# A change to a kernel

A Trainium2 kernel in raw Bass. Each change is traced through the code before it is run; then its result is given, and at the end why.

## The inputs

From the reference program:

~~~python
D_MODEL = 1024
BATCH = 1
SEQ = 128
DEPTH = 2
DEC_BATCH = 1
DEC_SEQ = 512
PAST_LEN = 128
GRID_W = 64
N_HEADS = 8
N_KV_HEADS = 2
HEAD_DIM = 64
ROPE_AXIS_DIM = HEAD_DIM // 2
ROPE_THETA = 10000.0
Q_BLOCK = 128
D_ATTN = N_HEADS * HEAD_DIM
D_KV = N_KV_HEADS * HEAD_DIM
CHUNK = 128
N_SGU_GROUPS = 4
SGU_GROUP_DIM = 64
D_SGU = N_SGU_GROUPS * SGU_GROUP_DIM
CONV_WIDTH = 3
N_CONV_GROUPS = 4
D_CONV = 256
D_MIX = D_ATTN + D_SGU + D_CONV
D_IN = D_ATTN + 2 * D_KV + 2 * D_SGU + 3 * D_CONV
N_EXPERT_GROUPS = 4
EXPERTS_PER_GROUP = 4
N_EXPERTS = N_EXPERT_GROUPS * EXPERTS_PER_GROUP
TOP_K_IN_GROUP = 2
D_EXPERT = 256
EPS = 1e-6
kernel_name = 'hybrid_diffusion_parallel_heads_step'
_drawn_inputs = setup_inputs
def setup_inputs(seed: int = 0) -> dict:
    key = jax.random.key(seed)
    ks = jax.random.split(key, 32)
    f32 = jnp.float32
    def nrm(k, shape, scale):
        return jax.random.normal(k, shape, f32) * scale
    def gain(k, shape):
        return 1.0 + 0.02 * jax.random.normal(k, shape, f32)
    D = D_MODEL
    return {
        'x_prompt': nrm(ks[0], (BATCH, SEQ, D), 1.0),
        'x_sample': nrm(ks[1], (DEC_BATCH, DEC_SEQ, D), 1.0),
        'cache_k': nrm(ks[2], (DEC_BATCH, DEPTH, PAST_LEN, N_KV_HEADS, HEAD_DIM), 1.0),
        'cache_v': nrm(ks[3], (DEC_BATCH, DEPTH, PAST_LEN, N_KV_HEADS, HEAD_DIM), 0.5),
        'c': nrm(ks[4], (DEC_BATCH, D), 1.0),
        'c_ctx': nrm(ks[5], (D,), 1.0),
        'w_ada': nrm(ks[6], (DEPTH, D, 6 * D), 0.5 * D ** -0.5),
        'b_ada': nrm(ks[7], (DEPTH, 6 * D), 0.02),
        'norm1': gain(ks[8], (DEPTH, D)),
        'w_in': nrm(ks[9], (DEPTH, D, D_IN), D ** -0.5),
        'q_norm': gain(ks[10], (DEPTH, HEAD_DIM)),
        'k_norm': gain(ks[11], (DEPTH, HEAD_DIM)),
        'sgu_w': nrm(ks[12], (DEPTH, N_SGU_GROUPS, CHUNK, CHUNK), CHUNK ** -0.5),
        'sgu_b': gain(ks[13], (DEPTH, N_SGU_GROUPS, CHUNK)),
        'conv_w': nrm(ks[14], (DEPTH, CONV_WIDTH, D_CONV), CONV_WIDTH ** -0.5),
        'out_norm': gain(ks[15], (DEPTH, D_MIX)),
        'w_out': nrm(ks[16], (DEPTH, D_MIX, D), D_MIX ** -0.5),
        'norm2': gain(ks[17], (DEPTH, D)),
        'router_g_w': nrm(ks[18], (DEPTH, D, N_EXPERT_GROUPS), D ** -0.5),
        'router_g_b': nrm(ks[19], (DEPTH, N_EXPERT_GROUPS), 0.01),
        'router_e_w': nrm(ks[20], (DEPTH, N_EXPERT_GROUPS, D, EXPERTS_PER_GROUP), D ** -0.5),
        'router_e_b': nrm(ks[21], (DEPTH, N_EXPERT_GROUPS, EXPERTS_PER_GROUP), 0.01),
        'moe_w1': nrm(ks[22], (DEPTH, N_EXPERTS, D, D_EXPERT), D ** -0.5),
        'moe_w3': nrm(ks[23], (DEPTH, N_EXPERTS, D, D_EXPERT), D ** -0.5),
        'moe_w2': nrm(ks[24], (DEPTH, N_EXPERTS, D_EXPERT, D), D_EXPERT ** -0.5),
        'final_norm': gain(ks[25], (D,)),
    }
def setup_inputs(seed=0):
    import zlib
    import numpy as np
    out = dict(_drawn_inputs(seed))
    spreads = {}
    factors = {'cache_k': 3.337,
     'cache_v': 2.776,
     'norm1': 2.748,
     'q_norm': 8.0,
     'sgu_b': 8.0,
     'out_norm': 3.333,
     'norm2': 4.001,
     'router_g_b': 7.496,
     'router_e_b': 8.0,
     'final_norm': 2.801}
    for name, (base, spread) in spreads.items():
        noise = np.random.default_rng([zlib.crc32(name.encode()), seed]).standard_normal(out[name].shape)
        drawn = base * np.exp(spread * noise) if base else spread * noise
        out[name] = __import__('jax').numpy.asarray(drawn.astype(out[name].dtype))
    for name, factor in factors.items():
        out[name] = (out[name] * factor).astype(out[name].dtype)
    return out
~~~

## The kernel

This version passes the check below. Parts that the changes do not touch are left out, as marked.

~~~python
from contextlib import ExitStack
import concourse.bass as bass
from concourse import mybir
P = 128
D = 1024
DEPTH = 2
NT = 5
NLT = 4
CTX = 4
TOK = NT * P
KD = D // P
NH, NKV, HD = 8, 2, 64
D_IN = 2048
NG, NE, EPG = 4, 16, 4
F = 256
EPS = 1e-6
U = 2048
N = 512
RAWS = 4
HLS = 3
PAIRS = 2 * TOK
MINB = NE
MAXB = PAIRS // P + NE
LB = MAXB
NOROW = 8192
CACHE, CTXK = 4, 5
NKEY = 6
# ... lines 28 to 32 left out
ALU = mybir.AluOpType
ACT = mybir.ActivationFunctionType
X = mybir.AxisListType.X
STREAM, START = [("ada", 0, n) for n in range(8)], [0]
# ... lines 37 to 41 left out
POS = {u: i for i, u in enumerate(STREAM)}
PER_LAYER = {
# ... lines 44 to 47 left out
    "sq": 2 * NT, "ssqk": 2 * NT, "rqk": 2 * NT, "kv_raw": NT, "sv_raw": NT, "q_final": NT, "k_final": NT,
    "z_done": NT, "shifted": 64, "tap2": 1, "conv_done": 1, "sgT_psum": 1, "sgT_ready": 1, "sgu_psum": 4, "sgu_done": 4,
    "v_hi": NKV, "v_lo": NKV, "k_hi": NKV, "k_lo": NKV, "kT_psum": NKEY, "kk": NKEY,
    "q_hi": NT, "q_lo": NT, "qT_psum": 2 * NT, "qT": 2 * NT, "scores": NT * NH, "nmax": NT * NH, "prob": NT * NH,
    "pT_psum": NT * NH, "pT_hi": NT * NH, "pT_lo": NT * NH, "pv": NT * NH, "o_low": 2 * NT, "o_read": 2 * NT,
    "attn_done": 2 * NT, "ss3": 3 * NT, "rstd3": NT, "mrg_ready": 3 * NT, "mT_psum": KD, "mT_hi": 2 * KD, "mT_lo": 2 * KD,
    "gate1_row": 32, "scale2_row": 32, "shift2_row": 32, "gate2_row": 32, "oproj_psum": 2 * NT, "oproj": 2 * NT,
# ... lines 55 to 58 left out
def f32(ap):
    return ap.bitcast(F32)
def build(nc, I, O):
    with ExitStack() as ctx:
        def sb(name, shape, dt=F32):
            return ctx.enter_context(nc.sbuf_tensor(name, shape, dt))
        sems = {}
        def sem(name):
            if name not in sems:
                sems[name] = ctx.enter_context(nc.semaphore(name))
            return sems[name]
        modrow = [nc.dram_tensor(f"modrow{l}", [2, 6 * D], F32, kind="Internal").ap() for l in range(DEPTH)]
        h2s = [nc.dram_tensor(f"h2s{l}", [TOK, D], F32, kind="Internal").ap() for l in range(DEPTH)]
        ys = nc.dram_tensor("ys", [MAXB * P, D], F32, kind="Internal").ap()
# ... lines 73 to 84 left out
        misc = sb("misc", [P, 1280])
# ... lines 86 to 106 left out
        ps = ctx.enter_context(nc.psum_tensor("ps", [P, 8, 512], F32))
        actHk = actH[:, :].rearrange("p (k t) -> p k t", k=KD)
        actLk = actL[:, :].rearrange("p (k t) -> p k t", k=KD)
        kk = actH[:, 0:3072].rearrange("p (c n) -> p c n", c=4)
        pTH = actH[:, 3072:4352].rearrange("p (b n) -> p b n", b=2)
        pTL = actL[:, 3072:4352].rearrange("p (b n) -> p b n", b=2)
        vv = [t[:, 4352:5120].rearrange("p (j n) -> p j n", j=NKEY) for t in (actH, actL)]
# ... lines 114 to 131 left out
        zp = aux[:, 2560:3840].rearrange("p (t n) -> p t n", t=NT)
        zn = aux[:, 3840:5120].rearrange("p (t n) -> p t n", t=NT)
        sgT = pbuf[:, 1024:1536].rearrange("p (g q) -> p g q", g=4)
        junk3 = pool[:, 11776:12288]
# ... lines 136 to 149 left out
        def tmp(*shape, dt=F32):
            n = 1
            for s_ in shape:
                n *= s_
            if dt == BF16:
                n //= 2
            v = rt[:, used[0]:used[0] + n]
            used[0] += n
            v = v if dt == F32 else v.bitcast(dt)
            names = " ".join("abcd"[:len(shape)])
            return v if len(shape) == 1 else v.rearrange(f"p ({names}) -> p {names}", **dict(zip("abcd", shape)))
# ... lines 161 to 166 left out
        M = tmp(2, NT, NE)
# ... lines 168 to 175 left out
        s_raw = [sem(f"raw_loaded{i}") for i in range(RAWS)]
        flat = ps[:, :, :].rearrange("p b n -> p (b n)")
        ORDER = (CTX, 0, 1, 2, 3)
        W_AT = {32: 8, 35: 9, 38: 10}
        def ada_bank(g):
            return 6 if g < 4 else 7
        block = ctx.enter_context(nc.Block())
        def at(name, l, n):
            return l * PER_LAYER[name] + n
        def unit_used(eng, i):
            kind, l, n = STREAM[i]
            if kind == "ada":
                eng.wait_ge(sem("ada_read"), at("ada_read", l, n + 1))
            else:
                eng.wait_ge(sem("w_lo"), at("w_lo", l, n + 1))
        def unit_loaded(eng, kind, l, n):
            i = POS[kind, l, n]
            eng.wait_ge(s_raw[i % RAWS], 16 * (i // RAWS + 1))
        def w_read(eng, l, i):
            if i % 2 == 0:
                eng.wait_ge(sem("w_used"), at("w_used", l, i // 2 + 1))
            elif i < 8:
                eng.wait_ge(sem("proj"), at("proj", l, NT * (i // 2 + 1)))
            else:
                eng.wait_ge(sem("oproj_psum"), at("oproj_psum", l, NT * (i // 2 - 3)))
        @block.sync
        def _(sp):
# ... lines 203 to 207 left out
            def row(ap):
                return ap.partition_broadcast(P)
# ... lines 210 to 227 left out
            def load_taps(l):
                sp.wait_ge(sem("modc_psum"), at("modc_psum", l, 1))
                sp.wait_ge(sem("piece_done"), at("piece_done", l, 4))
                sp.dma_start(cw.rearrange("p w n -> p (w n)"), row(I["conv_w"][l].rearrange("w n -> (w n)"))
                             ).then_inc(sem("taps_loaded"), 16)
                sp.dma_start(sgw, I["sgu_w"][l].rearrange("g p q -> p g q")).then_inc(sem("taps_loaded"), 16)
            for l in range(DEPTH):
                for i in range(START[l], START[l + 1]):
                    kind, ll, n = STREAM[i]
                    if i == START[l] + (20 if l == 0 else 12):
# ... lines 238 to 241 left out
                        sp.dma_start(zp[0:1, 1:NLT, :], z[P - 1:P, 0:NLT - 1, :]).then_inc(sh, 16)
                        sp.dma_start(zn[0:P - 1, :, :], z[1:P, :, :]).then_inc(sh, 16)
                        sp.dma_start(zn[P - 1:P, 0:NLT - 1, :], z[0:1, 1:NLT, :]).then_inc(sh, 16)
                        sp.wait_ge(sem("k_final"), at("k_final", l, NT))
                        sp.dma_start(O["new_k"][0, l].rearrange("s h d -> s (h d)"), kv[:, CTXK, 0:P]).then_inc(sem("out_done"), 16)
# ... lines 247 to 274 left out
                def expert(b):
                    return sp.value_load(ctl[0:1, bass.ds(b + 1, 1)], min_val=0, max_val=NE - 1)
                def load_w13(u, b, e):
                    if b is not None:
                        b = b + first if isinstance(b + first, int) else sp.snap(b + first, min_val=1, max_val=DEPTH * MAXB)
                        sp.wait_ge(sem(f"m_lo{u}"), b)
                    for j, w in enumerate((w1, w3)):
                        sp.dma_start(
                            raw[:, u, :].rearrange("p (k j f) -> p k j f", k=4, j=2)[:, :, j, :],
                            w[bass.ds(e, 1), u * N:(u + 1) * N, :].rearrange("a (k p) f -> p (a k) f", p=P)
                        ).then_inc(sem(f"m_raw{u}"), 16)
                def load_w2(b, e):
                    if b is not None:
                        b = b + first if isinstance(b + first, int) else sp.snap(b + first, min_val=1, max_val=DEPTH * MAXB)
                        sp.wait_ge(sem("m_lo2"), b)
                    sp.dma_start(raw[:, 2, :].rearrange("p (k n) -> p k n", k=2),
                                 w2[bass.ds(e, 1), :, :].rearrange("a (k p) n -> p (a k) n", p=P)
                                 ).then_inc(sem("m_raw2"), 16)
                def store_block(b, parity):
                    row = sp.snap(b * P, min_val=0, max_val=(MAXB - 1) * P)
                    count = sp.snap(b + first + 2, min_val=2, max_val=DEPTH * MAXB)
                    sp.wait_ge(sem("m_ya"), count)
                    sp.wait_ge(sem("m_yd"), count)
                    sp.dma_start(ys[bass.ds(row, P), :], yo[parity]).then_inc(sem(f"m_ys{parity}"), 16)
                unit_used(sp, START[l + 1] - RAWS)
                load_w13(0, None, 0)
                unit_used(sp, START[l + 1] - RAWS + 1)
                load_w13(1, None, 0)
                unit_used(sp, START[l + 1] - RAWS + 2)
                load_w2(None, 0)
                if l + 1 < DEPTH:
                    sp.wait_ge(sem("choice"), at("choice", l, 1))
                    load_params(l + 1)
                sp.wait_ge(sem("ctl_ready"), at("ctl_ready", l, 1))
                if l == 0:
                    sp.wait_ge(sem("ys_filled"), 16 * (MAXB - MINB))
                h = sp.value_load(ctl[0:1, 0:1], min_val=MINB // 2 - 2, max_val=MAXB // 2 - 2) + 1
                e = sp.value_load(ctl[0:1, 2:3], min_val=0, max_val=NE - 1)
                e2 = sp.value_load(ctl[0:1, 3:4], min_val=0, max_val=NE - 1)
                load_w13(0, 1, e)
                load_w13(1, 1, e)
                load_w13(0, 2, e2)
                with sp.Fori(0, h - 1) as pair:
                    for parity in range(2):
                        b = pair * 2 + 2 + parity
                        load_w2(b - 1, expert(b - 1))
                        load_w13(1, b, expert(b))
                        load_w13(0, b + 1, expert(b + 1))
                        store_block(b - 2, parity)
                load_w2(h * 2 - 1, expert(h * 2 - 1))
                load_w13(1, h * 2, expert(h * 2))
                load_w13(0, h * 2 + 1, expert(h * 2 + 1))
                store_block(h * 2 - 2, 0)
                load_w2(h * 2, expert(h * 2))
                load_w13(1, h * 2 + 1, expert(h * 2 + 1))
                store_block(h * 2 - 1, 1)
                load_w2(h * 2 + 1, expert(h * 2 + 1))
                if l + 1 < DEPTH:
                    load_taps(l + 1)
                store_block(h * 2, 0)
                store_block(h * 2 + 1, 1)
                first = first + h * 2 + 2
            for t in range(NT):
                sp.wait_ge(sem("y_final"), t + 1)
                dst = O["y_sample"][0, t * P:(t + 1) * P, :] if t < CTX else O["y_prompt"][0]
                sp.dma_start(dst, x[:, t, :]).then_inc(sem("y_out"), 16)
            sp.wait_ge(sem("y_out"), 16 * NT)
        @block.gpsimd
        def _(pl):
            pl.dma_start(ident[:, :], I["k_ident"]).then_inc(sem("ident_loaded"), 16)
            pl.dma_start(iota[:, :], I["k_iota"]).then_inc(sem("consts_loaded"), 16)
            pl.dma_start(pcon[:, :], I["k_pcon"]).then_inc(sem("consts_loaded"), 16)
            pl.dma_start(rt[:, 0:P], I["k_upper"]).then_inc(sem("consts_loaded"), 16)
            for l in range(DEPTH):
                pl.dma_start(cols[:, KD * (1 + l):KD * (2 + l)], I["norm1"][l].rearrange("(k p) -> p k", p=P),
                             allow_slow_non_contiguous=True).then_inc(sem("norm1_loaded"), 16)
            pl.dma_start(bias0, I["b_ada"][0, 0:4 * N].partition_broadcast(2)).then_inc(sem("bias0_in"), 16)
            pl.memset(nhalf[:, :], -0.5).then_inc(sem("nhalf_set"), 1)
            pl.wait_ge(sem("nhalf_set"), 1)
            steps = [0]
            def link(ins):
                steps[0] += 1
                ins.then_inc(sem("pool_step"), 1)
                pl.wait_ge(sem("pool_step"), steps[0])
            def rstd(src, dst, n, width, ready, count, done):
                pl.wait_ge(ready, count)
                link(pl.tensor_scalar(dst, src, 1.0 / width, EPS, ALU.mult, ALU.add))
                pl.tensor_tensor(dst, dst, nhalf[:, 0:n], ALU.pow).then_inc(done, 1)
            def row(ap):
                return ap.partition_broadcast(P)
            def bias_in(l, g):
                if l or g > 4:
                    pl.wait_ge(sem("piece_done"), at("piece_done", l, g))
                pl.dma_start(bpiece, I["b_ada"][l, g * N:(g + 1) * N].partition_broadcast(2)).then_inc(sem("bias_in"), 16)
            def rstd1(l):
                for t in range(NT):
                    rstd(stat[:, t:t + 1], stat[:, 8 + t:9 + t], 1, D, sem("ss1"), at("ss1", l, t + 1), sem("rstd1"))
            rstd1(0)
            first = pairs = 0
            for l in range(DEPTH):
                pl.wait_ge(sem("hT_psum"), at("hT_psum", l, KD))
                pl.memset(zp[:, :, :], 0.0).then_inc(sem("zpn_zero"), 1)
                pl.memset(zn[:, :, :], 0.0).then_inc(sem("zpn_zero"), 1)
                for i in range(2 * NT):
                    n = NH if i < NT else NKV
                    rstd(stat[:, 16:16 + n], stat[:, 24:24 + n], n, HD, sem("ssqk"), at("ssqk", l, i + 1), sem("rqk"))
                pl.wait_ge(sem("shifted"), at("shifted", l, 64))
                pl.wait_ge(sem("taps_loaded"), at("taps_loaded", l, 32))
                tap = lambda w: cw[:, w, :].unsqueeze(1).to_broadcast([P, NT, 256])
                link(pl.tensor_tensor(zp[:, :, :], zp[:, :, :], tap(0), ALU.mult))
                link(pl.tensor_tensor(z[:, :, :], z[:, :, :], tap(1), ALU.mult))
                link(pl.tensor_tensor(z[:, :, :], z[:, :, :], zp[:, :, :], ALU.add))
                link(pl.tensor_tensor(zn[:, :, :], zn[:, :, :], tap(2), ALU.mult))
                link(pl.tensor_tensor(z[:, :, :], z[:, :, :], zn[:, :, :], ALU.add))
                pl.tensor_tensor(mrg[:, :, 768:], mrg[:, :, 768:], z[:, :, :], ALU.mult).then_inc(sem("conv_done"), 1)
                pl.wait_ge(sem("conv_done"), at("conv_done", l, 1))
                pl.wait_ge(sem("sgu_done"), at("sgu_done", l, 4))
                def branch_stats(t):
                    pl.wait_ge(sem("ss3"), at("ss3", l, 3 * t + 3))
                    c = 32 + 3 * t
                    link(pl.tensor_scalar(stat[:, c:c + 1], stat[:, c:c + 1], 1.0 / 512, EPS, ALU.mult, ALU.add))
                    link(pl.tensor_scalar(stat[:, c + 1:c + 3], stat[:, c + 1:c + 3], 1.0 / 256, EPS, ALU.mult, ALU.add))
                    pl.tensor_tensor(stat[:, c + 16:c + 19], stat[:, c:c + 3], nhalf[:, 0:3], ALU.pow).then_inc(sem("rstd3"), 1)
                for g in range(4, 12):
                    bias_in(l, g)
                    if g in (6, 8, 10):
                        branch_stats(g // 2 - 3)
                    pl.wait_ge(sem("piece_done"), at("piece_done", l, g + 1))
                    pl.dma_start(modrow[l][:, g * N:(g + 1) * N], piece).then_inc(sem("piece_out"), 16)
                pl.dma_start(h2T.rearrange("p k n -> p (k n)"), row(I["norm2"][l])).then_inc(sem("norm2_row"), 16)
                pl.wait_ge(sem("piece_out"), at("piece_out", l, 128))
                for c in range(2):
                    pl.dma_start(grow[:, c, :], row(modrow[l][c, 2 * D:3 * D])).then_inc(sem("gate1_row"), 16)
                    pl.dma_start(arow[:, c, :], row(modrow[l][c, 4 * D:5 * D])).then_inc(sem("scale2_row"), 16)
                branch_stats(3)
                branch_stats(4)
                pl.wait_ge(sem("mT_psum"), at("mT_psum", l, KD))
                for c in range(2):
                    pl.dma_start(srow[:, c, :], row(modrow[l][c, 3 * D:4 * D])).then_inc(sem("shift2_row"), 16)
                if l == DEPTH - 1:
                    pl.dma_start(frow, row(I["final_norm"])).then_inc(sem("final_row"), 16)
                if l + 1 < DEPTH:
                    bias_in(l + 1, 0)
                for i in range(2 * NT):
                    nb, t = divmod(i, NT)
                    xs = x[:, t, nb * N:(nb + 1) * N]
                    pl.wait_ge(sem("oproj"), at("oproj", l, i + 1))
                    pl.tensor_tensor(xs, xs, otmp[:, i % 4, :], ALU.add).then_inc(sem("x_attn"), 1)
                for t in range(NT):
                    rstd(stat[:, t:t + 1], stat[:, 8 + t:9 + t], 1, D, sem("ss2"), at("ss2", l, t + 1), sem("rstd2"))
                    if l + 1 < DEPTH and t == 2:
                        bias_in(l + 1, 1)
                for c in range(2):
                    pl.dma_start(grow[:, c, :], row(modrow[l][c, 5 * D:6 * D])).then_inc(sem("gate2_row"), 16)
                if l + 1 < DEPTH:
                    bias_in(l + 1, 2)
                    bias_in(l + 1, 3)
                pl.wait_ge(sem("list_psum"), at("list_psum", l, 1))
                pl.memset(xg[:, 1, :], 0.0).then_inc(sem("xg_zero"), 1)
                pl.wait_ge(sem("xg_zero"), at("xg_zero", l, 1))
                def take_idx(b, parity):
                    pl.tensor_copy(idxc[:, parity:parity + 1], idxs[:, bass.ds(b, 1)]).then_inc(sem("m_idx"), 1)
                    pl.wait_ge(sem("m_idx"), b + first + 1)
                    pl.sem_inc(sem("pool_passed"), 1)
                def gather(parity):
                    pl.indirect_dma_start(xg[:, parity, :], None, h2s[l], bass.IndirectOffsetOnAxis(idxc[:, parity:parity + 1], 0),
                                          bounds_check=TOK - 1, oob_is_err=False).then_inc(sem(f"m_g{parity}"), 16)
                pl.wait_ge(sem("ctl_ready"), at("ctl_ready", l, 1))
                for p_ in range(2):
                    pl.wait_ge(sem(f"h2_stored{p_}"), at(f"h2_stored{p_}", l + 1, 0))
                h = pl.value_load(ctl[0:1, 0:1], min_val=MINB // 2 - 2, max_val=MAXB // 2 - 2) + 1
                for parity in range(2):
                    take_idx(parity, parity)
                    gather(parity)
                with pl.Fori(0, h) as pair:
                    for parity in range(2):
                        b = pair * 2 + parity
                        pl.wait_ge(sem(f"m_g{parity}"), (pair + pairs) * 16 + 16)
                        pl.sem_inc(sem("pool_passed"), 1)
                        take_idx(b + 2, parity)
                        pl.wait_ge(sem("m_tx"), (b + first) * 2 + 2)
                        pl.sem_inc(sem("pool_passed"), 1)
                        gather(parity)
                first, pairs = first + h * 2 + 2, pairs + h + 1
                for parity in range(2):
                    pl.wait_ge(sem(f"m_ys{parity}"), pairs * 16 + 16)
                    pl.sem_inc(sem("pool_passed"), 1)
                for t in range(NT):
                    for c, y in enumerate((y1[t], y2[t])):
                        pl.indirect_dma_start(y, None, ys, bass.IndirectOffsetOnAxis(slot[:, c * NT + t:c * NT + t + 1], 0)
                                              ).then_inc(sem(f"y_in{t}"), 16)
                rstd1(l + 1)
        @block.scalar
        def _(act):
            steps = [0]
            def link(ins):
                steps[0] += 1
                ins.then_inc(sem("act_step"), 1)
                act.wait_ge(sem("act_step"), steps[0])
            act.wait_ge(sem("c_loaded"), 32)
            act.activation(csil[:, :, :], csil[:, :, :], ACT.Silu).then_inc(sem("c_silu"), 1)
            def norm1_square(l, t):
                act.activation(y2[t], x[:, t, :], ACT.Square, accum_out=stat[:, t:t + 1]).then_inc(sem("ss1"), 1)
            def norm1_scale(l, t):
                if l < DEPTH:
                    act.wait_ge(sem("rstd1"), at("rstd1", l, t + 1))
                    act.activation(xr[t], x[:, t, :], ACT.Identity, scale=stat[:, 8 + t:9 + t]).then_inc(sem("xr_ready"), 1)
            for t in range(NT):
                act.wait_ge(sem(f"x_loaded{t}"), 16)
                norm1_square(0, t)
            for t in range(NT):
                norm1_scale(0, t)
            first = pairs = 0
            for l in range(DEPTH):
                def split_hi(i):
                    unit_loaded(act, "w", l, i)
                    if i >= HLS:
                        w_read(act, l, i - HLS)
                    act.activation(wH[:, i % HLS, :], raw[:, POS["w", l, i] % RAWS, :], ACT.Copy).then_inc(sem("w_hi"), 1)
                split_hi(0)
                for k in range(KD):
                    act.wait_ge(sem("hT_psum"), at("hT_psum", l, k + 1))
                    if k == 0:
                        act.wait_ge(sem("a1_ready"), at("a1_ready", l, 1))
                    if k >= 2:
                        act.wait_ge(sem("h_lo"), at("h_lo", l, k - 1))
                    act.activation(hf[:, k % 2, 0:512], ps[:, 5 + 2 * (k % 2), :], ACT.Identity,
                                   bias=modc[:, k, 0:1], scale=modc[:, KD + k, 0:1]).then_inc(sem("h_full"), 1)
                    act.activation(hf[:, k % 2, 512:640], ps[:, 6, 0:P], ACT.Identity,
                                   bias=modc[:, k, 1:2], scale=modc[:, KD + k, 1:2]).then_inc(sem("h_full"), 1)
                    act.wait_ge(sem("h_full"), at("h_full", l, 2 * k + 2))
                    act.activation(actHk[:, k, :], hf[:, k % 2, :], ACT.Copy).then_inc(sem("h_hi"), 1)
                    if k == 2:
                        split_hi(1)
                split_hi(2)
                act.wait_ge(sem("params_loaded"), at("params_loaded", l, 15 * 16))
                done = 3
                for gi in range(4 * NT):
                    nb, t = divmod(gi, NT)
                    bank = ps[:, gi % 8, :]
                    if t == 0:
                        while done < min(8, 2 * nb + 4 + 1):
                            split_hi(done)
                            done += 1
                    act.wait_ge(sem("proj"), at("proj", l, gi + 1))
                    free = sem("proj_read")
                    if nb == 0:
                        if gi:
                            act.wait_ge(sem("ssqk"), at("ssqk", l, gi))
                        else:
                            act.wait_ge(sem("h_lo"), at("h_lo", l, KD))
                        act.activation(pbuf[:, 0:512], bank, ACT.Square).then_inc(sem("sq"), 1)
                        act.activation(mrg[:, t, 0:512], bank, ACT.Copy).then_inc(free, 1)
                    elif nb == 1:
                        j = t if t < CTX else CTXK
                        act.wait_ge(sem("ssqk"), at("ssqk", l, gi))
                        act.activation(pbuf[:, 0:P], bank[:, 0:P], ACT.Square).then_inc(sem("sq"), 1)
                        act.activation(kv[:, j, :], bank[:, 0:256], ACT.Copy).then_inc(sem("kv_raw"), 1)
                        act.activation(mrg[:, t, 512:768], bank[:, 256:512], ACT.Copy).then_inc(free, 1)
                    elif nb == 2:
                        act.activation(sv[:, t, :], bank[:, 0:256], ACT.Copy).then_inc(sem("sv_raw"), 1)
                        act.activation(mrg[:, t, 768:1024], bank[:, 256:512], ACT.Copy).then_inc(free, 1)
                    else:
                        act.activation(z[:, t, :], bank[:, 0:256], ACT.Copy).then_inc(free, 1)
                act.wait_ge(sem("sgT_psum"), at("sgT_psum", l, 1))
                act.activation(sgT[:, :, :].rearrange("p g q -> p (g q)"), ps[:, 7, :], ACT.Copy).then_inc(sem("sgT_ready"), 1)
                kf = kv[:, :, 0:P].rearrange("p j (v d) -> p j v d", v=NKV)
                for v in range(NKV):
                    act.activation(kdup[:, :, v, 0:2, :], kf[:, :, v, :].unsqueeze(2).to_broadcast([P, NKEY, 2, HD]), ACT.Copy
                                   ).then_inc(sem("k_hi"), 1)
                for v in range(NKV):
                    act.activation(vv[v][:, :, 0:HD], kv[:, :, P + HD * v:P + HD * (v + 1)], ACT.Copy).then_inc(sem("v_hi"), 1)
                for j in range(NKEY):
                    act.wait_ge(sem("kT_psum"), at("kT_psum", l, j + 1))
                    act.activation(kk[:, :, j * P:(j + 1) * P], ps[:, j % 2, :].rearrange("p (c n) -> p c n", c=4),
                                   ACT.Copy).then_inc(sem("kk"), 1)
                def q_hi(t):
                    act.wait_ge(sem("q_final"), at("q_final", l, ORDER[t] + 1))
                    if t:
                        act.wait_ge(sem("qT_psum"), at("qT_psum", l, 2 * t))
                    act.activation(qhl[:, :, 0, :], mrg[:, ORDER[t], 0:512].rearrange("p (h d) -> p h d", h=NH), ACT.Copy
                                   ).then_inc(sem("q_hi"), 1)
                def q_out(t, r):
                    act.wait_ge(sem("qT_psum"), at("qT_psum", l, 2 * t + r + 1))
                    act.activation(qT[:, t % 2, 4 * r:4 * r + 4, :].rearrange("p h n -> p (h n)"), ps[:, 7, :], ACT.Copy
                                   ).then_inc(sem("qT"), 1)
                def o_low(g):
                    t, r = divmod(g, 2)
                    act.wait_ge(sem("pv"), at("pv", l, 4 * g + 4))
                    act.activation(mrg[:, ORDER[t], 256 * r:256 * r + 256].rearrange("p (h d) -> p h d", h=4),
                                   ps[:, 6, :].rearrange("p (h s d) -> p h s d", h=4, s=2)[:, :, 1, :], ACT.Copy
                                   ).then_inc(sem("o_low"), 1)
                act.wait_ge(sem("kT_psum"), at("kT_psum", l, NKEY))
                def branch_squares(t):
                    act.wait_ge(sem("attn_done"), at("attn_done", l, 2 * t + 2))
                    if t == 0:
                        act.wait_ge(sem("conv_done"), at("conv_done", l, 1))
                        act.wait_ge(sem("sgu_done"), at("sgu_done", l, 4))
                    for j, (a, b) in enumerate(((0, 512), (512, 768), (768, 1024))):
                        if 3 * t + j:
                            act.wait_ge(sem("ss3"), at("ss3", l, 3 * t + j))
                        act.activation(junk3[:, 0:b - a], mrg[:, ORDER[t], a:b], ACT.Square,
                                       accum_out=stat[:, 32 + 3 * t + j:33 + 3 * t + j]).then_inc(sem("ss3"), 1)
                q_hi(0)
                q_out(0, 0)
                q_out(0, 1)
                q_hi(1)
                for u in range(NT * NH + 1):
                    if u < NT * NH:
                        t, h = divmod(u, NH)
                        keys = 5 * P if t else P
                        act.wait_ge(sem("nmax"), at("nmax", l, u + 1))
                        if u >= 2:
                            act.wait_ge(sem("pT_psum"), at("pT_psum", l, u - 1))
                        act.activation(prob[:, u % 2, 0:keys], flat[:, 2 * N * (u % 2):2 * N * (u % 2) + keys], ACT.Exp, bias=nmax[:, u % 2:u % 2 + 1],
                            accum_out=rsum[:, u % 16:u % 16 + 1]).then_inc(sem("prob"), 1)
                    if u >= 1:
                        v = u - 1
                        keys = 5 * P if v >= NH else P
                        act.wait_ge(sem("pT_psum"), at("pT_psum", l, v + 1))
                        if v >= 2:
                            act.wait_ge(sem("pv"), at("pv", l, v - 1))
                        act.activation(pTH[:, v % 2, 0:keys], flat[:, 4 * N:4 * N + keys],
                                       ACT.Copy).then_inc(sem("pT_hi"), 1)
                    if u >= 2 and (u - 2) % 4 == 3:
                        o_low((u - 2) // 4)
                    if u in W_AT:
                        split_hi(W_AT[u])
                    if u == NLT * NH + 3:
                        branch_squares(NLT - 1)
                    if u < NLT * NH:
                        t, h = divmod(u, NH)
                        if h < 2:
                            q_out(t + 1, h)
                        if h == 3 and t:
                            branch_squares(t - 1)
                        if h == 2 and t + 2 < NT:
                            q_hi(t + 2)
                o_low(2 * NT - 1)
                branch_squares(NT - 1)
                for k in range(KD):
                    act.wait_ge(sem("mT_psum"), at("mT_psum", l, k + 1))
                    on = cols[:, k:k + 1]
                    act.activation(actHk[:, k, 0:512], ps[:, 5 + 2 * (k % 2), :], ACT.Identity, scale=on).then_inc(sem("mT_hi"), 1)
                    act.activation(actHk[:, k, 512:640], ps[:, 6, 0:P], ACT.Identity, scale=on).then_inc(sem("mT_hi"), 1)
                split_hi(11)
                act.wait_ge(sem("out_done"), 32 * (l + 1))
                for t in range(NT):
                    act.wait_ge(sem("x_attn"), at("x_attn", l, NT + t + 1))
                    if t:
                        act.wait_ge(sem("ss2"), at("ss2", l, t))
                    act.activation(yb, x[:, t, :], ACT.Square, accum_out=stat[:, t:t + 1]).then_inc(sem("ss2"), 1)
                for t in range(NT):
                    act.wait_ge(sem("h2T_psum"), at("h2T_psum", l, t + 1))
                    act.dma_start(h2s[l][t * P:(t + 1) * P, :], h2b[:, t % 2, :]).then_inc(sem(f"h2_stored{t % 2}"), 16)
                    if t:
                        act.wait_ge(sem("logits"), at("logits", l, t))
                    b0 = 2 * (t % 2)
                    act.activation(h2T.rearrange("p k n -> p (k n)"), ps[:, b0:b0 + 2, :].rearrange("p b n -> p (b n)"),
                                   ACT.Copy).then_inc(sem("h2T"), 1)
                def m_split(i, b):
                    act.wait_ge(sem(f"m_raw{i}"), (b + 1) * (32 if i < 2 else 16))
                    act.activation(wH[:, i, :], raw[:, i, :], ACT.Copy).then_inc(sem(f"m_hi{i}"), 1)
                w_read(act, l, 11)
                for i in range(2):
                    act.wait_ge(sem("rt_exp_in"), at("rt_exp_in", l, i + 1))
                    e_ = (ex, d_)[i]
                    act.activation(e_, e_, ACT.Exp).then_inc(sem("rt_exp"), 1)
                m_split(0, first)
                m_split(1, first)
                act.activation(nmax[:, 2:4], nmax[:, 0:2], ACT.Silu)
                def x_hi(h, b):
                    act.wait_ge(sem("m_tx"), b * 2 + h + 1)
                    act.activation(actH[:, N * h:N * h + N], ps[:, 1 + h, :], ACT.Copy).then_inc(sem("m_xh"), 1)
                def block_body(b, parity, pair, left):
                    if left >= 1:
                        x_hi(0, b + 1)
                    m_split(2, b)
                    act.wait_ge(sem("m_w13"), b * 2 + 2)
                    act.activation(hid[:, 0:F], ps[:, 0, 0:F], ACT.Silu).then_inc(sem("m_sg"), 1)
                    act.wait_ge(sem("m_th"), b + 1)
                    act.activation(hTH.rearrange("p k n -> p (k n)"), ps[:, 3, 0:F], ACT.Copy).then_inc(sem("m_hh"), 1)
                    if left >= 1:
                        m_split(1, b + 1)
                        x_hi(1, b + 1)
                    if left >= 2:
                        act.wait_ge(sem("m_w13"), b * 2 + 3)
                        m_split(0, b + 2)
                    act.wait_ge(sem("m_w2"), b + 1)
                    act.wait_ge(sem(f"m_ys{parity}"), pair * 16 + 16)
                    act.activation(yo[parity][:, 0:N], ps[:, 4, :], ACT.Copy).then_inc(sem("m_ya"), 1)
                act.wait_ge(sem("ctl_ready"), at("ctl_ready", l, 1))
                h = act.value_load(ctl[0:1, 0:1], min_val=MINB // 2 - 2, max_val=MAXB // 2 - 2) + 1
                if l == 0:
                    act.sem_inc(sem("m_ya"), 1)
                    act.sem_inc(sem("m_ys0"), 16)
                x_hi(0, first)
                x_hi(1, first)
                act.wait_ge(sem("m_w13"), first * 2 + 1)
                m_split(0, first + 1)
                with act.Fori(0, h) as pair:
                    for parity in range(2):
                        block_body(pair * 2 + first + parity, parity, pair + pairs, 2)
                block_body(h * 2 + first, 0, h + pairs, 1)
                block_body(h * 2 + first + 1, 1, h + pairs, 0)
                first, pairs = first + h * 2 + 2, pairs + h + 1
                for t in range(NT + 2):
                    if t < NT:
                        act.wait_ge(sem(f"y_in{t}"), 32 * (l + 1))
                        act.activation(y1[t], y1[t], ACT.Identity, scale=gate[:, 0, t:t + 1]).then_inc(sem("y_scaled"), 1)
                    if 1 <= t <= NT:
                        act.wait_ge(sem("x_moe"), at("x_moe", l, t))
                        norm1_square(l + 1, t - 1)
                    if t >= 2:
                        norm1_scale(l + 1, t - 2)
            act.wait_ge(sem("out_done"), 16 * 2 * DEPTH)
        @block.vector
        def _(dve):
            steps = [0]
            def link(ins):
                steps[0] += 1
                ins.then_inc(sem("dve_step"), 1)
                dve.wait_ge(sem("dve_step"), steps[0])
            def bc(ap, n):
                return ap.unsqueeze(len(ap.shape)).to_broadcast([*ap.shape, n])
            def mid(ap, n):
                return ap.unsqueeze(1).to_broadcast([P, n, *ap.shape[1:]])
            dve.wait_ge(sem("consts_loaded"), 48)
            dve.tensor_copy(upper[:, :], rt[:, 0:P]).then_inc(sem("upper_ready"), 1)
            dve.memset(ones[:, :], 1.0).then_inc(sem("upper_ready"), 1)
            dve.wait_ge(sem("upper_ready"), 2)
            def piece_add(l, g):
                dve.wait_ge(sem("ada_read"), at("ada_read", l, 2 * g + 2))
                if l == 0 and g < 4:
                    dve.wait_ge(sem("bias0_in"), 16)
                else:
                    dve.wait_ge(sem("bias_in"), 16 * (12 * l + g - 3))
                if 0 < g < 4:
                    dve.wait_ge(sem("modc_part"), at("modc_part", l, g))
# ... lines 714 to 719 left out
            def modc_out(l):
                dve.wait_ge(sem("modc_psum"), at("modc_psum", l, 1))
                link(dve.tensor_copy(modc[:, :, :].rearrange("p k c -> p (k c)"), ps[:, 7, 0:32]))
                if l == 0:
                    dve.wait_ge(sem("norm1_loaded"), 16 * DEPTH)
                dve.scalar_tensor_tensor(out=modc[:, KD:, :], in0=modc[:, KD:, :], scalar=1.0,
                                         in1=bc(cols[:, KD * (1 + l):KD * (2 + l)], 2), op0=ALU.add, op1=ALU.mult
                                         ).then_inc(sem("a1_ready"), 1)
            def final_norm(t):
                dve.wait_ge(sem("rstd1"), at("rstd1", DEPTH, t + 1))
                dve.scalar_tensor_tensor(out=x[:, t, :], in0=x[:, t, :], scalar=stat[:, 8 + t:9 + t], in1=frow,
                                         op0=ALU.mult, op1=ALU.mult).then_inc(sem("y_final"), 1)
# ... lines 732 to 735 left out
            for l in range(DEPTH):
                def split_lo(i):
                    dve.wait_ge(sem("w_hi"), at("w_hi", l, i + 1))
                    dve.tensor_tensor(wL[:, i % HLS, :], raw[:, POS["w", l, i] % RAWS, :], f32(wH[:, i % HLS, :]),
                                      ALU.subtract).then_inc(sem("w_lo"), 1)
# ... lines 741 to 759 left out
                for gi in range(4 * NT):
# ... lines 761 to 765 left out
                    if nb < 2:
                        H = NH if nb == 0 else NKV
                        final = "q_final" if nb == 0 else "k_final"
                        j = t if t < CTX else CTXK
                        W = H * HD
# ... lines 771 to 802 left out
                def sgu_out(g):
                    dve.wait_ge(sem("sgu_psum"), at("sgu_psum", l, g + 1))
                    u_ = mrg[:, :, 512 + 64 * g:576 + 64 * g]
                    dve.scalar_tensor_tensor(out=u_, in0=ps[:, 2 + g, 0:320].rearrange("p (t c) -> p t c", t=NT),
                                             scalar=sgb[:, g:g + 1], in1=u_, op0=ALU.add, op1=ALU.mult
                                             ).then_inc(sem("sgu_done"), 1)
                for g in range(3):
                    sgu_out(g)
                def q_lo(t):
                    dve.wait_ge(sem("q_hi"), at("q_hi", l, t + 1))
                    dve.tensor_tensor(qhl[:, :, 1, :], mrg[:, ORDER[t], 0:512].rearrange("p (h d) -> p h d", h=NH),
                                      f32(qhl[:, :, 0, :]), ALU.subtract).then_inc(sem("q_lo"), 1)
                def o_high(g):
                    t, r = divmod(g, 2)
                    dst = mrg[:, ORDER[t], 256 * r:256 * r + 256].rearrange("p (h d) -> p h d", h=4)
                    dve.wait_ge(sem("o_low"), at("o_low", l, g + 1))
                    c = (8 * t + 4 * r) % 16
                    link(dve.reciprocal(rinv[:, 4 * r:4 * r + 4], rsum[:, c:c + 4]))
                    dve.tensor_tensor(dst, ps[:, 6, :].rearrange("p (h s d) -> p h s d", h=4, s=2)[:, :, 0, :], dst,
                                      ALU.add).then_inc(sem("o_read"), 1)
                    dve.wait_ge(sem("o_read"), at("o_read", l, g + 1))
                    dve.tensor_tensor(dst, dst, bc(rinv[:, 4 * r:4 * r + 4], HD), ALU.mult).then_inc(sem("attn_done"), 1)
                def normalise(t):
                    dve.wait_ge(sem("rstd3"), at("rstd3", l, t + 1))
                    dve.wait_ge(sem("attn_done"), at("attn_done", l, 2 * t + 2))
                    for j, (a, b) in enumerate(((0, 512), (512, 768), (768, 1024))):
                        c = 48 + 3 * t + j
                        dve.tensor_scalar(mrg[:, ORDER[t], a:b], mrg[:, ORDER[t], a:b], stat[:, c:c + 1], None, ALU.mult
                                          ).then_inc(sem("mrg_ready"), 1)
# ... lines 832 to 834 left out
                for u in range(NT * NH + 1):
                    if u < NT * NH:
                        t, h = divmod(u, NH)
                        keys = 5 * P if t else P
                        dve.wait_ge(sem("scores"), at("scores", l, u + 1))
                        if u >= 2:
                            dve.wait_ge(sem("prob"), at("prob", l, u - 1))
                        dve.tensor_reduce(nmax[:, u % 2:u % 2 + 1], flat[:, 2 * N * (u % 2):2 * N * (u % 2) + keys], X, ALU.max, negate=True).then_inc(sem("nmax"), 1)
                    if u >= 1:
                        v = u - 1
                        keys = 5 * P if v >= NH else P
                        dve.wait_ge(sem("pT_hi"), at("pT_hi", l, v + 1))
                        dve.tensor_tensor(pTL[:, v % 2, 0:keys], flat[:, 4 * N:4 * N + keys],
                                          f32(pTH[:, v % 2, 0:keys]), ALU.subtract).then_inc(sem("pT_lo"), 1)
                    if u >= 2 and (u - 2) % 4 == 3:
                        o_high((u - 2) // 4)
# ... lines 851 to 906 left out
                def first_max(v, m, out):
                    link(dve.tensor_reduce(m, v, X, ALU.max))
                    link(dve.tensor_tensor(eq, v, bc(m, 4), ALU.is_equal))
                    link(dve.tensor_tensor(eq, eq, mid(pri, NT), ALU.mult))
                    link(dve.tensor_reduce(sm, eq, X, ALU.max))
                    link(dve.tensor_tensor(out, eq, bc(sm, 4), ALU.is_equal))
# ... lines 913 to 929 left out
                def m_split(i, b):
                    dve.wait_ge(sem(f"m_hi{i}"), b + 1)
                    dve.tensor_tensor(wL[:, i, :], raw[:, i, :], f32(wH[:, i, :]), ALU.subtract).then_inc(sem(f"m_lo{i}"), 1)
# ... lines 933 to 988 left out
                def x_lo(h, b):
                    dve.wait_ge(sem("m_xh"), b * 2 + h + 1)
                    dve.tensor_tensor(actL[:, N * h:N * h + N], ps[:, 1 + h, :], f32(actH[:, N * h:N * h + N]),
                                      ALU.subtract).then_inc(sem("m_xl"), 1)
# ... lines 993 to 1038 left out
        def _(pe):
            pe.wait_ge(sem("c_silu"), 1)
            pe.wait_ge(sem("ident_loaded"), 16)
            def three(out, aH, aL, slot_, cols_, first, last):
                pe.matmul(out, aH, wH[:, slot_, cols_], start=first, stop=False)
                pe.matmul(out, aH, wL[:, slot_, cols_], start=False, stop=False)
                return pe.matmul(out, aL, wH[:, slot_, cols_], start=False, stop=last)
            def ada_mm(l, j):
                g, kt = divmod(j, KD)
                if kt == 0 and (g or l):
                    pe.wait_ge(sem("piece_done"), at("piece_done", l, g))
                if kt % 4 == 0:
                    unit_loaded(pe, "ada", l, j // 4)
                w = raw[:, POS["ada", l, j // 4] % RAWS, :].rearrange("p (k n) -> p k n", k=4)
                m = pe.matmul(ps[0:2, ada_bank(g), :], csil[:, kt, :], w[:, kt % 4, :], start=(kt == 0), stop=(kt == KD - 1))
                if kt % 4 == 3:
                    m.then_inc(sem("ada_read"), 1)
            def modc_cols(l, g):
                pe.wait_ge(sem("piece_done"), at("piece_done", l, g + 1))
                for j in range(4):
                    m = pe.transpose(ps[:, 7, 8 * g + 2 * j:8 * g + 2 * j + 2], piece[:, j * P:(j + 1) * P], ident[0:2, 0:2])
                m.then_inc(sem("modc_psum" if g == 3 else "modc_part"), 1)
            def ada_piece(l, g):
                for j in range(KD * g, KD * (g + 1)):
                    ada_mm(l, j)
# ... lines 1064 to 1067 left out
            for l in range(DEPTH):
                pe.wait_ge(sem("xr_ready"), at("xr_ready", l, NT))
                def h_chunk(k):
                    if k >= 1:
                        pe.wait_ge(sem("h_full"), at("h_full", l, 2 * k))
                    for t in range(NT):
                        bank = 6 if t == CTX else 5 + 2 * (k % 2)
                        m = pe.transpose(ps[:, bank, P * (t % 4):P * (t % 4) + P], xr[t][:, k * P:(k + 1) * P], ident[:, :])
                    m.then_inc(sem("hT_psum"), 1)
# ... lines 1077 to 1099 left out
                pe.wait_ge(sem("taps_loaded"), at("taps_loaded", l, 32))
                for g in range(4):
                    m = pe.transpose(ps[:, 7, g * P:(g + 1) * P], sgw[:, g, :], ident[:, :])
                m.then_inc(sem("sgT_psum"), 1)
                pe.wait_ge(sem("sgT_ready"), at("sgT_ready", l, 1))
                for j in range(NKEY):
# ... lines 1106 to 1114 left out
                def q_round(t, r):
                    if r == 0:
                        pe.wait_ge(sem("q_lo"), at("q_lo", l, t + 1))
                    if t or r:
                        pe.wait_ge(sem("qT"), at("qT", l, 2 * t + r))
                    for h in range(4):
                        m = pe.transpose(ps[:, 7, h * P:(h + 1) * P],
                                         f32(qhl[:, 4 * r + h, :, :].rearrange("p s d -> p (s d)")), ident[:, :])
                    m.then_inc(sem("qT_psum"), 1)
# ... lines 1124 to 1128 left out
                for u in range(NT * NH + 2):
# ... lines 1130 to 1142 left out
                    if 1 <= u <= NT * NH:
# ... lines 1144 to 1148 left out
                        for c in range(nk):
                            m = pe.transpose(ps[:, 4 + c // 4, (c % 4) * P:(c % 4) * P + P], prob[:, w % 2, c * P:(c + 1) * P], ident[:, :])
                        m.then_inc(sem("pT_psum"), 1)
                    if u >= 2:
                        w = u - 2
# ... lines 1154 to 1159 left out
                        for c, j in enumerate(slots):
                            pe.matmul(ps[:, 6, o:o + P], pTH[:, w % 2, c * P:(c + 1) * P], vv[h // 4][:, j, :],
                                      start=(c == 0), stop=False, skip_group_check=True)
                            m = pe.matmul(ps[:, 6, o:o + HD], pTL[:, w % 2, c * P:(c + 1) * P], vv[h // 4][:, j, 0:HD],
                                          start=False, stop=(c == len(slots) - 1), skip_group_check=True)
                        m.then_inc(sem("pv"), 1)
                    if u < NLT * NH:
                        t, h = divmod(u, NH)
# ... lines 1168 to 1178 left out
                def merged_chunk(k):
                    for t in range(NT):
                        if k == 0:
                            pe.wait_ge(sem("mrg_ready"), at("mrg_ready", l, 3 * ORDER.index(t) + 3))
                        if t == 0 and k >= 2:
                            pe.wait_ge(sem("mT_lo"), at("mT_lo", l, 2 * k - 2))
                        if t == CTX and k >= 1:
                            pe.wait_ge(sem("mT_lo"), at("mT_lo", l, 2 * k))
                        bank = 6 if t == CTX else 5 + 2 * (k % 2)
                        m = pe.transpose(ps[:, bank, P * (t % 4):P * (t % 4) + P], mrg[:, t, k * P:(k + 1) * P], ident[:, :])
                    m.then_inc(sem("mT_psum"), 1)
# ... lines 1190 to 1250 left out
                def x_chunks(h, b, parity, pair):
                    if h == 0:
                        pe.wait_ge(sem(f"m_g{parity}"), (pair + 1) * 16)
                    for k in range(4):
                        m = pe.transpose(ps[:, 1 + h, k * P:(k + 1) * P], xg[:, parity, h * N + k * P:h * N + (k + 1) * P], ident[:, :])
                    m.then_inc(sem("m_tx"), 1)
                def w13(h, b):
                    pe.wait_ge(sem("m_xl"), b * 2 + h + 1)
                    pe.wait_ge(sem(f"m_lo{h}"), b + 1)
                    for k in range(4):
                        kt = 4 * h + k
                        m = three(ps[:, 0, :], xTH[:, kt, :], xTL[:, kt, :], h, slice(k * N, (k + 1) * N), kt == 0, kt == KD - 1)
                    m.then_inc(sem("m_w13"), 1)
# ... lines 1264 to 1295 left out
def shape_constants():
# ... lines 1297 to 1315 left out
    return {
        "k_ident": np.eye(P, dtype=np.float32),
        "k_iota": np.tile(np.arange(P, dtype=np.float32), (P, 1)),
# ... lines 1319 to 1322 left out
_OUTS = [("y_prompt", (1, 128, 1024)), ("y_sample", (1, 512, 1024)),
         ("new_k", (1, 2, 128, 2, 64)), ("new_v", (1, 2, 128, 2, 64))]
def kernel(**inputs):
# ... lines 1326 to 1329 left out
    arrays, I, O = {}, {}, {}
    for name, a in {**inputs, **shape_constants()}.items():
        a = np.ascontiguousarray(a)
        arrays[f"in_{name}"] = a
        I[name] = nc.dram_tensor(f"in_{name}", a.shape, mybir.dt.from_np(a.dtype), kind="ExternalInput").ap()
    for name, shape in _OUTS:
        O[name] = nc.dram_tensor(f"out_{name}", shape, F32, kind="ExternalOutput").ap()
# ... lines 1337 to 1340 left out
~~~

## The check

Each version is built for the chip and then run in the instruction-level simulator with its race detector on. The run must end, and the outputs must be finite and agree with the reference within bounds. A version can fail by a data race, a semaphore race, a deadlock, NaN or inf, wrong values, a read of memory that it has not written, or a refusal by the build. The simulator fills memory that was never written with NaN and refuses most reads of bytes that still belong to an earlier tile.

## Change 1, to the kernel above

~~~diff
--- before.py
+++ after.py
@@ -383,8 +383,10 @@
                 tap = lambda w: cw[:, w, :].unsqueeze(1).to_broadcast([P, NT, 256])
                 link(pl.tensor_tensor(zp[:, :, :], zp[:, :, :], tap(0), ALU.mult))
                 link(pl.tensor_tensor(z[:, :, :], z[:, :, :], tap(1), ALU.mult))
+                link(pl.tensor_tensor(zn[:, :, :], zn[:, :, :], tap(2), ALU.mult))
+                pl.wait_ge(sem("sgT_psum"), at("sgT_psum", l, 1))
+                bias_in(l, 4)
                 link(pl.tensor_tensor(z[:, :, :], z[:, :, :], zp[:, :, :], ALU.add))
-                link(pl.tensor_tensor(zn[:, :, :], zn[:, :, :], tap(2), ALU.mult))
                 link(pl.tensor_tensor(z[:, :, :], z[:, :, :], zn[:, :, :], ALU.add))
                 pl.tensor_tensor(mrg[:, :, 768:], mrg[:, :, 768:], z[:, :, :], ALU.mult).then_inc(sem("conv_done"), 1)
                 pl.wait_ge(sem("conv_done"), at("conv_done", l, 1))
@@ -396,7 +398,8 @@
                     link(pl.tensor_scalar(stat[:, c + 1:c + 3], stat[:, c + 1:c + 3], 1.0 / 256, EPS, ALU.mult, ALU.add))
                     pl.tensor_tensor(stat[:, c + 16:c + 19], stat[:, c:c + 3], nhalf[:, 0:3], ALU.pow).then_inc(sem("rstd3"), 1)
                 for g in range(4, 12):
-                    bias_in(l, g)
+                    if g > 4:
+                        bias_in(l, g)
                     if g in (6, 8, 10):
                         branch_stats(g // 2 - 3)
                     pl.wait_ge(sem("piece_done"), at("piece_done", l, g + 1))
@@ -580,6 +583,14 @@
                 q_out(0, 1)
                 q_hi(1)
                 for u in range(NT * NH + 1):
+                    if u >= 1:
+                        v = u - 1
+                        keys = 5 * P if v >= NH else P
+                        act.wait_ge(sem("pT_psum"), at("pT_psum", l, v + 1))
+                        if v >= 2:
+                            act.wait_ge(sem("pv"), at("pv", l, v - 1))
+                        act.activation(pTH[:, v % 2, 0:keys], flat[:, 4 * N:4 * N + keys],
+                                       ACT.Copy).then_inc(sem("pT_hi"), 1)
                     if u < NT * NH:
                         t, h = divmod(u, NH)
                         keys = 5 * P if t else P
@@ -588,14 +599,6 @@
                             act.wait_ge(sem("pT_psum"), at("pT_psum", l, u - 1))
                         act.activation(prob[:, u % 2, 0:keys], flat[:, 2 * N * (u % 2):2 * N * (u % 2) + keys], ACT.Exp, bias=nmax[:, u % 2:u % 2 + 1],
                             accum_out=rsum[:, u % 16:u % 16 + 1]).then_inc(sem("prob"), 1)
-                    if u >= 1:
-                        v = u - 1
-                        keys = 5 * P if v >= NH else P
-                        act.wait_ge(sem("pT_psum"), at("pT_psum", l, v + 1))
-                        if v >= 2:
-                            act.wait_ge(sem("pv"), at("pv", l, v - 1))
-                        act.activation(pTH[:, v % 2, 0:keys], flat[:, 4 * N:4 * N + keys],
-                                       ACT.Copy).then_inc(sem("pT_hi"), 1)
                     if u >= 2 and (u - 2) % 4 == 3:
                         o_low((u - 2) // 4)
                     if u in W_AT:
~~~

### Trace

1. Hunks in order.
 - Pool, conv: `zn *= tap(2)` moves ahead of `z += zp`; a wait on `sgT_psum` and `bias_in(l, 4)` follow it. Touched: zn, z, zp, cw, bpiece, semaphores `pool_step`, `sgT_psum`, `bias_in` and, for l=1, `piece_done`.
 - Pool, piece loop: g = 4 no longer calls `bias_in`.
 - Scalar, attention: the `pT_hi` copy moves ahead of the Exp. Touched: pTH, PSUM banks 4 and 5, prob, rsum, banks 0 to 3, `pT_psum`, `pv`, `nmax`, `prob`, `pT_hi`.

2. Conv arithmetic. New order: zp·tap0, z·tap1, zn·tap2, z+zp, z+zn, then the product into mrg. zn is read only by `z += zn`, still later. Each step but the product, which is followed by a wait on `conv_done`, is in `link`, whose wait on `pool_step` takes the count just raised, so cross-core staleness on Pool is excluded. The operands of zn·tap2 have their DMAs behind `shifted` 64 and `taps_loaded` 32. Same values.

3. Does the early bias DMA overwrite taps? The views of bpiece, piece, cw and sgw are in left-out lines. `misc` has 1280 columns, exactly cw 768 plus sgw 512, and `load_taps` waits for `piece_done` 4 and `modc_psum`, which points to shared bytes. Readers of cw are tap(0), tap(1), tap(2): all three are completed by `link` before `bias_in(l, 4)`. Readers of sgw are the four PE transposes; the last increments `sgT_psum`, and matmul-class work completes in order on PE. The new wait covers them: 1 for l=0, 2 for l=1. Later sgu matmuls need the sgT copy made from bank 7, not sgw. Either sharing is covered.

4. Waits lost ahead of `bias_in(l, 4)`, beside the links of the two adds: `conv_done` and `sgu_done`. What could they guard? The product into mrg and sgu outputs use mrg, z and banks 2 to 5, none tied by a printed line to bpiece. Pool still waits on both before `branch_stats` and modrow stores. Scalar's `branch_squares(0)` waits on both itself; `normalise` waits on `rstd3`, raised after both.

5. Can DVE now write `piece` too soon? `piece_add(l, 4)` waits for `bias_in` 16*(12l+1): 16, then 208. That DMA is still issued after all tap reads and sgw reads, so a write of piece sharing those bytes is ordered through it. The body of piece_add is partly left out.

6. `bias_in` counts. l=0: g=4 gives 16, g=5 gives 32 after `piece_done` 5. Layer 1 pieces 0 to 3 follow g=11, then g=4 waits `piece_done` at(1, 4). The call count is still one per piece, since the loop skips g=4. One DMA is in flight at a time, as each next call waits for the previous piece; no mixed completions.

7. Could the `sgT_psum` wait block? PE needs projections, their readers, and `taps_loaded`. Those readers need `rqk`, whose ten Pool `rstd` calls precede this point. No printed wait before the transposes names `conv_done` or bias 4. It closes.

8. Scalar swap, by hand. u=0: no copy, Exp 0 on `nmax` 1. u=1: the copy needs `pT_psum` 1, made from prob 0, already issued. u=20: the copy of v=19 needs `pT_psum` 20 and `pv` 18. Transpose 19 needs Exp 19 from trip 19 and, for banks 4/5, `pT_lo` of 18, which follows `pT_hi` of trip 19. `pv` 18 is w=17, at PE trip 19. None needs Exp 20. u=40: only the copy runs.

9. Is there a cycle through bank 6? w=4 at PE trip 6 needs `o_read` 1 (waits there are left out); `o_low(0)` ends trip 5 on Scalar, waiting for `pv` 4 from PE trip 5. The copy at u=7 needs `pv` 5, after it. DVE does nmax(u) before pT_lo(u-1), so it never holds nmax(u) behind the copy of the same trip.

10. Did anyone lean on `pT_hi` implying Exp u? DVE's nmax reuse waits on `prob` u-1 itself; o_high's rsum reads follow `o_low`, hence `pv` and `prob`. Exp u overwrites prob[u%2], last transposed at u-2; `pT_psum` u-1 is still waited. pTH reuse keeps `pv` v-1. The copy reads banks 4/5 while DVE reduces banks 0 to 3: no shared bank, and pT_lo waits for `pT_hi`. `q_out` stays after Exp u, so qT reuse keeps its `nmax` order.

11. Forecast: no fault is found. The riskiest access is the bpiece DMA beside cw and sgw; the linked `tap(2)` multiply and `pl.wait_ge(sem("sgT_psum"), ...)` close it. The left-out layout is the remaining doubt.

Verdict before the run: it passes the check (chance of passing: 87 in 100).

### Result

The version passed the check.

## Why change 1 passed

A near version failed with a data race:

~~~text
RaceCondition: Single-core race (core 0)
WRITE(misc) without proper synchronization with prior op READ(misc) which is PE instruction #569, but this WRITE is only synchronized with PE instructions through #568. The current op is SDMA packets on SWDGE queue 0 (qPoolDynamic) engines 0,1 (#7 on engine 0).
Prior Instruction I-5901 :  PE Matmult wait:S[taps_loaded]>=32 out=[dt.float32@ps_set+3584:[[4096, 128], [1, 128]]] in=[dt.float32@ident_set:[[128, 128], [1, 128]], dt.float32@misc_set+768:[[1280, 128], [1, 128]]] start_tensor_calc=True stop_tensor_calc=True is_transpose=True tile_size=(128, 128) tile_position=(0, 0) 
[cut]
~~~

From that version to this one:

~~~diff
--- before.py
+++ after.py
@@ -385,4 +385,5 @@
                 link(pl.tensor_tensor(z[:, :, :], z[:, :, :], tap(1), ALU.mult))
                 link(pl.tensor_tensor(zn[:, :, :], zn[:, :, :], tap(2), ALU.mult))
+                pl.wait_ge(sem("sgT_psum"), at("sgT_psum", l, 1))
                 bias_in(l, 4)
                 link(pl.tensor_tensor(z[:, :, :], z[:, :, :], zp[:, :, :], ALU.add))
~~~

The easiest place to break is the bias DMA that now starts inside the conv sequence. In the near version `bias_in(l, 4)` followed the linked `tap(2)` multiply directly. The message shows its write into `misc` against a PE transpose that reads `misc_set+768`, a [128, 128] block after the 768 columns of the taps, that is `sgw[:, 0, :]`. That transpose carries `wait:S[taps_loaded]>=32`, and the DMA was ordered with PE only through the instruction before it.

The line that differs is `pl.wait_ge(sem("sgT_psum"), at("sgT_psum", l, 1))`. The PE raises that semaphore on the last of its four `sgw` transposes, and the TensorE page states that matmuls complete in program order, so the wait covers all four. The tap reads of cw are closed separately: each of the three multiplies sits in `link`, which waits on `pool_step` for completion.

Before the change, `bias_in(l, 4)` came after `pl.wait_ge(sem("sgu_done"), at("sgu_done", l, 4))`. The sgu results need sgT, copied out of bank 7 after `sgT_psum`, so that wait very likely gave the same protection indirectly; the sgu matmul lines are left out.

The Scalar swap is sound: the copy for v needs `pT_psum` v+1, which by the trace's reading of the partly left-out PE loop needs no Exp later than that of the previous trip.

On a chip. No chip run of this version is shown, and a pass in the simulator leaves that open.

The trace in hindsight. The forecast was right. Step 3 decided it: the `tap` reads end in `link`, the `sgw` reads end at `sgT_psum`. Step 4 is incomplete rather than false: it asks what the lost `sgu_done` wait guarded and answers only for bpiece through printed lines; the old order after the `sgw` reads very likely went through it, though the sgu matmul lines are left out. Step 9 says `pv` 5 comes at "the copy at u=7"; the copy at u has v = u-1 and waits `pv` v-1, so u=7 does give 5, recounted. Steps 3, 5, 7, 8 and 9 rested partly on left-out lines. The near message settles the open doubt of step 3: the bias DMA does write in `misc`, where `sgw` starts at column 768.

To carry over. When a DMA into a reused buffer is moved ahead of a wait, list every engine that still reads the old contents and find for each a completed wait: a Pool link covers only Pool's reads, and PE's transposes of the neighbouring view need another wait, on `sgT_psum` or on a semaphore raised behind it, as `sgu_done` very likely was.
